# A change to a kernel

A Trainium2 kernel in Tile for eight cores. Each change is traced through the code before it is run; then its result is given, and at the end why.

## The inputs

From the reference program:

~~~python
D_MODEL = 2048
BATCH = 1
SEQ = 256
DEPTH = 2
HEAD_DIM = 64
SGU_WIDTH = D_MODEL // 2
N_SGU_HEADS = SGU_WIDTH // HEAD_DIM
SGU_HEAD_DIM = SGU_WIDTH // N_SGU_HEADS
CHUNK = 128
ATTN_WIDTH = D_MODEL - SGU_WIDTH
N_Q_HEADS = ATTN_WIDTH // HEAD_DIM
N_KV_HEADS = 4
GROUP = N_Q_HEADS // N_KV_HEADS
WINDOW = 128
BLOCK = 128
NUM_BUCKETS = 32
MAX_DISTANCE = 128
IN_WIDTH = 2 * SGU_WIDTH + N_Q_HEADS * HEAD_DIM + 2 * N_KV_HEADS * HEAD_DIM
D_FF = -(-8 * D_MODEL // (3 * 256)) * 256
EPS = 1e-6
NEG_INF = -1e30
kernel_name = "hybrid_sgu_swa_sink_trunk"
_drawn_inputs = setup_float32
def setup_float32(seed: int = 0) -> dict:
    key = jax.random.key(0)
    ks = jax.random.split(key, 20)
    f32 = jnp.float32
    nrm = lambda k, shape, sc: jax.random.normal(k, shape, f32) * sc
    gain = lambda k, shape: 1.0 + 0.02 * jax.random.normal(k, shape, f32)
    return {
        "x": jax.random.normal(ks[0], (BATCH, SEQ, D_MODEL), f32),
        "rel_bias": nrm(ks[1], (NUM_BUCKETS, N_Q_HEADS), 0.1),
        "norm1_g": gain(ks[2], (DEPTH, D_MODEL)),
        "w_in": nrm(ks[3], (DEPTH, D_MODEL, IN_WIDTH), D_MODEL ** -0.5),
        "sgu_norm_g": gain(ks[4], (DEPTH, N_SGU_HEADS, SGU_HEAD_DIM)),
        "sgu_w": nrm(ks[5], (DEPTH, N_SGU_HEADS, CHUNK, CHUNK), CHUNK ** -0.5),
        "sgu_b": gain(ks[6], (DEPTH, N_SGU_HEADS, CHUNK)),
        "q_norm_g": gain(ks[7], (DEPTH, HEAD_DIM)),
        "k_norm_g": gain(ks[8], (DEPTH, HEAD_DIM)),
        "sinks": nrm(ks[9], (DEPTH, N_Q_HEADS), 0.5),
        "out_norm_a": gain(ks[10], (DEPTH, SGU_WIDTH)),
        "out_norm_b": gain(ks[11], (DEPTH, ATTN_WIDTH)),
        "w_out": nrm(ks[12], (DEPTH, D_MODEL, D_MODEL), D_MODEL ** -0.5),
        "norm2_g": gain(ks[13], (DEPTH, D_MODEL)),
        "w_gate": nrm(ks[14], (DEPTH, D_MODEL, D_FF), D_MODEL ** -0.5),
        "w_up": nrm(ks[15], (DEPTH, D_MODEL, D_FF), D_MODEL ** -0.5),
        "w_down": nrm(ks[16], (DEPTH, D_FF, D_MODEL), D_FF ** -0.5),
    }
def setup_float32(seed=0):
    import zlib
    import numpy as np
    out = dict(_drawn_inputs(seed))
    spreads = {}
    factors = {'sgu_norm_g': 7.437,
     'sgu_b': 4.959,
     'q_norm_g': 4.72,
     'k_norm_g': 4.646,
     'out_norm_a': 3.962,
     'out_norm_b': 3.755,
     'norm2_g': 3.852,
     'sinks': 5.55}
    for name, (base, spread) in spreads.items():
        noise = np.random.default_rng([zlib.crc32(name.encode()), seed]).standard_normal(out[name].shape)
        drawn = base * np.exp(spread * noise) if base else spread * noise
        out[name] = __import__('jax').numpy.asarray(drawn.astype(out[name].dtype))
    for name, factor in factors.items():
        out[name] = (out[name] * factor).astype(out[name].dtype)
    return out
def setup_inputs():
    return {k: jnp.asarray(v).astype(jnp.bfloat16) for k, v in setup_float32(0).items()}
~~~

## The kernel

This version passes the check below. Parts that the changes do not touch are left out, as marked.

~~~python
import math
import ml_dtypes
import numpy as np
import concourse.bass as bass
from concourse import mybir
BF = mybir.dt.bfloat16
F32 = mybir.dt.float32
F16 = mybir.dt.float16
I32 = mybir.dt.int32
ACT = mybir.ActivationFunctionType
ALU = mybir.AluOpType
AX = mybir.AxisListType
NCORE = 8
D = 2048
KC = 16
DEPTH = 2
FF = 704
FG = ((0, 384), (384, 320))
EPS = 1e-6
NEG = -1e30
GRP = [list(range(8))]
RS_K, RS_M, RS_A, RS_B = 0.5904024839401245, 1594403072.0, -2.0283148808302176, 1.8489747711995892
# ... lines 23 to 38 left out
def _bucket(n):
    n = np.maximum(n, 0)
    nf = np.maximum(n, 1).astype(np.float32)
    large = 16 + (np.log(nf / np.float32(16)) / np.float32(math.log(8.0)) * np.float32(16)).astype(np.int32)
    return np.where(n < 16, n, np.minimum(large, 31))
def _onehot():
    oh = np.zeros((33, 384), np.float32)
    oh[32, :] = NEG
    for i in range(128, 256):
        oh[32, i] = 0.0
        oh[int(_bucket(np.array([255 - i]))[0]), i] = 1.0
    return oh.astype(ml_dtypes.bfloat16)
def kernel(tc, ins, outs):
# ... lines 52 to 58 left out
    scr = nc.dram_tensor("rb_scr", [2, 384], BF)
# ... lines 60 to 62 left out
    with contextlib.ExitStack() as st:
        const = st.enter_context(tc.sbuf_pool(name="const", bufs=1))
        wp = st.enter_context(tc.sbuf_pool(name="wp", bufs=1))
        sb = st.enter_context(tc.sbuf_pool(name="sb", bufs=1))
# ... lines 67 to 70 left out
        for b in range(2):
            xt = const.tile([128, D], BF, name=f"xin{b}")
            xin.append(xt)
        xres = [const.tile([128, 256], F32, name=f"xres{b}") for b in range(2)]
        xown = [const.tile([128, 256], BF, name=f"xown{b}") for b in range(2)]
        win = [wp.tile([128, KC, 512], BF, name=f"win{l}") for l in range(1)] * 2
        wo = [wp.tile([128, KC, 256], BF, name=f"wo{l}") for l in range(1)] * 2
        wg1 = wp.tile([128, KC, 320], BF, name="wg_1")
        wu1 = wp.tile([128, KC, 320], BF, name="wu_1")
        wg = [[wp.tile([128, KC, 384], BF, name=f"wg{l}_0"), wg1] for l in range(2)]
        wu = [[wp.tile([128, KC, 384], BF, name=f"wu{l}_0"), wu1] for l in range(2)]
        wd = [wp.tile([128, 6, D], BF, name="wd")] * 2
        kvo = (pid // 2) * 64
        loads = []
        def wdma(out, in_, depth=4):
            d = nc.sync.dma_start(out=out, in_=in_)
            if depth and len(loads) >= depth:
                tc.add_manual_dep(
                    d.ins, loads[-depth].ins.name,
                    mybir.DependencyInfo(mybir.DependencyClass.Sync, mybir.DependencyReason.DATA),
                    reason="bounded prefetch",
                )
            loads.append(d)
        def load_win(l, part, depth=5):
            w = ins["w_in"][l]
            for q in range(4):
                cs = slice(4 * q, 4 * q + 4)
                rows_ = w[512 * q : 512 * q + 512, :]
                rows_ = rows_.rearrange("(c p) n -> p c n", p=128)
                pieces = (
                    ((0, pid * 128 + 2048, 128), (128, kvo + 3072, 64), (192, kvo + 3328, 64)),
                    ((256, pid * 128, 128), (384, pid * 128 + 1024, 128)),
                )[part]
                for dst, off, n in pieces:
                    wdma(win[l][:, cs, dst : dst + n], rows_[:, :, bass.ds(off, n)], depth)
        def load_wo(l, depth=5):
            w = ins["w_out"][l].rearrange("(c p) n -> p c n", p=128)
            for q in range(4):
                cs = slice(4 * q, 4 * q + 4)
                wdma(wo[l][:, cs, :], w[:, cs, :], depth)
        def load_gu(l, groups=(0, 1)):
            for g in groups:
                o, n = FG[g]
                for w, t in (("w_gate", wg), ("w_up", wu)):
                    src = ins[w][l].rearrange("(c p) n -> p c n", p=128)
                    for q in range(8):
                        cs = slice(2 * q, 2 * q + 2)
                        wdma(t[l][g][:, cs, :], src[:, cs, o : o + n])
        def load_wd(l):
            if l == 0:
                nc.gpsimd.memset(wd[l][64:128, 5, :], 0.0)
            for k in range(6):
                n = 128 if k < 5 else 64
                for hf in range(2):
                    wdma(
                        wd[l][0:n, k, 1024 * hf : 1024 * hf + 1024],
                        ins["w_down"][l][128 * k : 128 * k + n, 1024 * hf : 1024 * hf + 1024],
                    )
        nc.scalar.preload_act_table(ACT.Gelu)
        def load_x(b):
            for hf in range(2):
                nc.sync.dma_start(
                    out=xin[b][:, 1024 * hf : 1024 * hf + 1024],
                    in_=x_in[0, 128 * b : 128 * b + 128, 1024 * hf : 1024 * hf + 1024],
                )
# ... lines 136 to 139 left out
        sw = const.tile([128, 4, 128], BF, name="sw")
        mask = const.tile([128, 128], BF, name="mask")
        gs = const.tile([128, 4, 64], BF, name="gs")
# ... lines 143 to 152 left out
        ident = const.tile([128, 128], BF, name="ident")
        nc.scalar.dma_start(out=ident[:], in_=c_ident[:, :])
        identh = const.tile([128, 128], F16, name="identh")
        nc.vector.tensor_copy(identh[:], ident[:])
        rows0 = const.tile([16, 128], BF, name="rows0")
        nc.scalar.dma_start(out=rows0[:], in_=ins["norm1_g"][0].rearrange("(c p) -> c p", p=128))
        oh = const.tile([33, 384], BF, name="oh")
        nc.gpsimd.dma_start(out=oh[:], in_=c_oh[:, :])
        relb = const.tile([33, 2], BF, name="relb")
        nc.vector.memset(relb[:], 1.0)
        nc.gpsimd.dma_start(out=relb[0:32, :], in_=ins["rel_bias"][:, :])
        rows = const.tile([18, 128], BF, name="rows")
# ... lines 165 to 174 left out
        anti = const.tile([128, 128], BF, name="anti")
        nc.gpsimd.dma_start(out=anti[:], in_=c_anti[:, :])
        snk = const.tile([128, 4], BF, name="snk")
        nc.gpsimd.dma_start(
            out=snk[:], in_=ins["sinks"][:, :].rearrange("l h -> (l h)").unsqueeze(0).to_broadcast([128, 4])
        )
        G = const.tile([128, 34], F32, name="G")
        Gq = const.tile([128, 2, 3], F32, name="Gq")
        gs8 = const.tile([128, 4, 64], F32, name="gs8")
        nsnk = const.tile([128, 4], F32, name="nsnk")
        rbs = const.tile([2, 384], BF, name="rbs")
        T = const.tile([128, 2, 256], BF, name="T")
        wT = const.tile([128, 4, 128], BF, name="wT")
        SQD = math.sqrt(float(D))
        def constants():
            yield "at", 3500
            yield "pe", 16
            pg0 = ptp.tile([128, 16], BF, name="pg0", tag="tp")
# ... lines 193 to 197 left out
            prb = ptp.tile([2, 384], F32, name="prb", tag="tp")
            nc.tensor.matmul(prb[:], lhsT=relb[:], rhs=oh[:], start=True, stop=True)
            yield "act", 1000
            nc.scalar.copy(rbs[:], prb[:])
            nc.scalar.dma_start(out=scr[:, :], in_=rbs[:])
            yield "at", 9300
            yield "act", 400
            nc.scalar.dma_start(out=T[:], in_=bass.AP(scr, 0, [[1, 128], [384, 2], [1, 256]]))
            yield "at", 11000
            yield "pe", 18
            pg = ptp.tile([128, 18], BF, name="pg", tag="tp")
# ... lines 209 to 211 left out
            nc.vector.tensor_scalar(out=G[:, 16:22], in0=G[:, 16:22], scalar1=SQD, scalar2=None, op0=ALU.mult)
            nc.vector.tensor_scalar(out=G[:, 22:26], in0=G[:, 22:26], scalar1=32.0, scalar2=None, op0=ALU.mult)
            nc.vector.tensor_scalar(out=G[:, 28:30], in0=G[:, 28:30], scalar1=8.0, scalar2=None, op0=ALU.mult)
            for l in range(2):
                nc.vector.tensor_copy(Gq[:, l, 0:2], G[:, 26 + l : 27 + l].to_broadcast([128, 2]))
                nc.vector.tensor_copy(Gq[:, l, 2:3], G[:, 28 + l : 29 + l])
            yield "set", "G"
            yield "at", 19200
            yield "pe", 512
            pw = ptp.tile([128, 4, 128], BF, name="pw", tag="tp")
            for i in range(4):
                nc.tensor.transpose(pw[:, i, :], sw[:, i, :], ident[:])
            yield "dve", 620
            nc.vector.tensor_tensor(out=wT[:], in0=pw[:], in1=mask[:].unsqueeze(1).to_broadcast([128, 4, 128]), op=ALU.mult)
            yield "dve", 70
            nc.vector.tensor_scalar(out=nsnk[:], in0=snk[:], scalar1=-1.0, scalar2=None, op0=ALU.mult)
            nc.gpsimd.tensor_scalar(out=gs8[:], in0=gs[:], scalar1=8.0, scalar2=None, op0=ALU.mult)
            yield "set", "W"
            yield "at", 21500
            for b in range(2):
                nc.gpsimd.tensor_copy(xres[b][:], xown[b][:])
            yield "set", "xres"
        qnz = [const.tile([128, 384], F16, name=f"qnz{b}") for b in range(2)]
        hbuf = [const.tile([128, 768], BF, name=f"h{b}") for b in range(2)]
        for b in range(2):
            nc.gpsimd.memset(qnz[b][:], 0.0)
            nc.gpsimd.memset(hbuf[b][:, 704:768], 0.0)
        mixs = [const.tile([128, 260], BF, name=f"mixs{b}") for b in range(2)]
        xs = [const.tile([128, 258], F16, name=f"xs{b}") for b in range(2)]
        part = xin
        rA = [const.tile([128, NCORE, 260], BF, name=f"rA{b}") for b in range(2)]
        rD = [const.tile([128, NCORE, 256], BF, name=f"rD{b}") for b in range(2)]
        rX = [const.tile([128, NCORE, 258], F16, name=f"rX{b}") for b in range(2)]
        fin = [const.tile([128, 256], BF, name=f"fin{b}") for b in range(2)]
        xT0 = [const.tile([128, KC, 128], F16, name=f"xT0_{b}") for b in range(2)]
        rF = [t[:].bitcast(BF).rearrange("p c t -> p (c t)").rearrange("p (r f) -> p r f", r=NCORE) for t in xT0]
        qk = [[const.tile([128, 3, 128], F16, name=f"qk{l}{b}") for b in range(2)] for l in range(2)]
        vb = [[const.tile([128, 64], BF, name=f"vb{l}{b}") for b in range(2)] for l in range(2)]
        def rstd(dst, src, n, eps=None):
            w = src.shape[1]
            xh = sb.tile([128, w], F32, name="nxh", bufs=6)
            y = sb.tile([128, w], F32, name="ny", bufs=4)
            t = sb.tile([128, w], F32, name="nt", bufs=4)
            yield "dve", 80
            nc.vector.tensor_scalar(
                out=xh[:], in0=src, scalar1=float(n * EPS) if eps is None else eps, scalar2=RS_K, op0=ALU.add, op1=ALU.mult
            )
            yield "dve", 70
            nc.vector.tensor_scalar(
                out=y[:].bitcast(I32), in0=xh[:].bitcast(I32), scalar1=-0.5, scalar2=RS_M, op0=ALU.mult, op1=ALU.add
            )
            if w == 1:
                yield "dve", 130
                nc.vector.scalar_tensor_tensor(out=t[:], in0=y[:], scalar=y[:], in1=xh[:], op0=ALU.mult, op1=ALU.mult)
            else:
                yield "dve", 70
                nc.vector.tensor_tensor(out=t[:], in0=y[:], in1=y[:], op=ALU.mult)
                yield "dve", 70
                nc.vector.tensor_tensor(out=t[:], in0=t[:], in1=xh[:], op=ALU.mult)
            yield "dve", 70
            nc.vector.scalar_tensor_tensor(out=xh[:], in0=t[:], scalar=RS_A, in1=t[:], op0=ALU.add, op1=ALU.mult)
            yield "dve", 70
            nc.vector.scalar_tensor_tensor(out=dst, in0=xh[:], scalar=RS_B, in1=y[:], op0=ALU.add, op1=ALU.mult)
        scl = [const.tile([128, 1], F32, name=f"scl{b}") for b in range(2)]
        eps = [const.tile([128, 1], F32, name=f"eps{b}") for b in range(2)]
        def set_eps(b):
            nc.vector.tensor_scalar(
                out=eps[b][:], in0=scl[b][:], scalar1=scl[b][:], scalar2=float(D * EPS), op0=ALU.mult, op1=ALU.mult
            )
        def xstat(b):
            ss = sb.tile([128, 1], F32, name=f"ss{b}", bufs=2)
            v = rX[b][:, :, 256:258].bitcast(F32).rearrange("p r o -> p o r")
            yield "dve", 85
            nc.vector.tensor_reduce(out=ss[:], in_=v, axis=AX.X, op=ALU.add)
            r = sb.tile([128, 1], F32, name=f"r{b}", bufs=2)
            yield from rstd(r[:], ss[:], D, eps=eps[b][:])
            e64 = sb.tile([128, 1], F32, name=f"e64{b}", bufs=2)
            yield "dve", 70
            nc.vector.tensor_scalar(
                out=e64[:], in0=ss[:], scalar1=eps[b][:], scalar2=64 * EPS, op0=ALU.add, op1=ALU.mult
            )
            yield "dve", 70
            nc.vector.tensor_tensor(out=scl[b][:], in0=scl[b][:], in1=r[:], op=ALU.mult)
            yield "dve", 130
            set_eps(b)
            return r, e64
        st0 = [const.tile([128, 1], F32, name=f"st0_{b}") for b in range(2)]
        hT = [const.tile([128, 6, 128], BF, name=f"hT{b}") for b in range(2)]
        XT_AT = (2800, 11000)
        QKV_AT = [5700, 7400, 8900, 10100]
        UV_AT = [13500, 15300, 16800, 18200]
        EXCH = 3300
        def start(b):
            yield "at", XT_AT[b]
            sh = sb.tile([128, 4], F32, name="sh", bufs=2)
            jk = rD[b][:].rearrange("p r f -> p (r f)")
            def sq_act(i):
                cs = slice(512 * i, 512 * i + 512)
                yield "act", 520
                nc.scalar.activation(jk[:, cs], xin[b][:, cs], ACT.Square, accum_out=sh[:, i : i + 1])
            def sq_dve(i):
                cs = slice(512 * i, 512 * i + 512)
                yield "dve", 600
                nc.vector.scalar_tensor_tensor(
                    out=jk[:, cs], in0=xin[b][:, cs], scalar=1.0, in1=xin[b][:, cs],
                    op0=ALU.mult, op1=ALU.mult, accum_out=sh[:, i : i + 1],
                )
            def second():
                yield "at", XT_AT[b] + 950
                yield from sq_dve(3)
                yield "set", ("sq", b)
            yield "spawn", second()
            yield from sq_act(0)
            yield from sq_act(1)
            yield "at", XT_AT[b] + 950
            yield from sq_act(2)
            yield "wait", ("sq", b)
            yield "dve", 70
            nc.vector.tensor_reduce(out=st0[b][:], in_=sh[:], axis=AX.X, op=ALU.add)
            yield from rstd(scl[b][:], st0[b][:], D)
            dg = [sb.tile([128, 128], BF, name=f"dg{i}", bufs=2) for i in range(2)]
            yield "dve", 100
            nc.vector.tensor_scalar(out=dg[0][:], in0=ident[:], scalar1=scl[b][:], scalar2=None, op0=ALU.mult)
            yield "dve", 130
            nc.vector.scalar_tensor_tensor(
                out=dg[1][:], in0=ident[:], scalar=scl[b][:], in1=dg[0][:], op0=ALU.mult, op1=ALU.subtract
            )
            for q in range(4):
                yield "pe", 1024
                if b == 0 and q == 2:
                    px = pz.tile([128, 4, 128], F32, name="px", tag="z1")
                elif b == 0 and q == 3:
                    px = pde.tile([128, 4, 128], F32, name="px", tag="de")
                else:
                    px = ptp.tile([128, 4, 128], F32, name="px", tag="tp")
# ... lines 347 to 354 left out
            def on_act(i0):
                yield "act", 251 * (4 - i0)
                for i in range(i0, 4):
                    c = 4 * q + i
                    nc.scalar.activation(xT0[b][:, c, :], px[:, i, :], ACT.Copy, scale=G[:, c : c + 1])
            def on_dve(n):
                yield "dve", 150 * n
                nc.vector.tensor_tensor(
                    out=xT0[b][:, 4 * q : 4 * q + n, :],
                    in0=px[:, 0:n, :],
                    in1=G[:, 4 * q : 4 * q + n].unsqueeze(2).to_broadcast([128, n, 128]),
                    op=ALU.mult,
                )
# ... lines 368 to 375 left out
        def lhs_x(b, l, c):
            if l == 0:
                return xT0[b][:, c, :]
            return rX[b][:, c // 2, (c % 2) * 128 : (c % 2) * 128 + 128]
        def stage_ab(cc, sem, l, b):
# ... lines 381 to 383 left out
                def stats():
                    rr["r"], rr["e"] = yield from xstat(b)
                    yield "set", ("r", l, b)
# ... lines 387 to 391 left out
            def mm(i, q):
                if zs[i] is None:
                    pool, tag = (pde, "de") if early else (pz, f"z{i}")
                    zs[i] = pool.tile([128, 512], F32, name=f"z{i}", tag=tag)
                for c in range(4 * q, 4 * q + 4):
                    nc.tensor.matmul(
                        zs[i][:, 0:256], lhsT=lhs_x(b, l, c), rhs=win[l][:, c, 256 * i : 256 * i + 256],
                        start=(c == 0), stop=(c == KC - 1),
                    )
            for q in range(4):
                if l == 0:
                    yield "wait", ("xt", b, q)
                    yield "at", QKV_AT[q]
                yield "pe", 4 * 256
                mm(0, q)
            if l:
                yield "wait", ("r", l, b)
                r, e64 = rr["r"][:], rr["e"][:]
            if not early:
# ... lines 411 to 423 left out
            yield from sgu(l, b, zs[1], r)
            yield "wait", ("attn", l, b)
            mx = mixs[b]
            cc.remote_dma_broadcast_einops(
                rA[b][:].bitcast(F32), mx[:].bitcast(F32), remote_sem=sem, repeat="R p f -> S p R f"
            )
            cc.wait_inc(sem, 16, acquire=[rA[b][:]])
            yield "set", ("mix", l, b)
            yield "d", EXCH
        def attention(l, b, z, r, e64):
            mx = mixs[b]
            stats = mx[:, 256:260].bitcast(F32)
            s3 = sb.tile([128, 3], F32, name="s3", bufs=2)
            j3 = sb.tile([128, 192], BF, name="j3q", bufs=2)
            yield "act", 700
            for h in (2, 0, 1):
                nc.scalar.activation(
# ... lines 441 to 443 left out
            r3 = sb.tile([128, 3], F32, name="r3", bufs=2)
# ... lines 445 to 460 left out
            if l == 0:
                yield "wait", "G"
            yield "pe", 384
            tq = ptp.tile([128, 3, 128], F16, name="tq", tag="tp")
            for i in range(3):
                nc.tensor.transpose(tq[:, i, :], qn[:, 128 * i : 128 * i + 128], identh[:])
            yield "dve", 470
            nc.vector.tensor_tensor(
                out=qk[l][b][:], in0=tq[:], in1=Gq[:, l, :].unsqueeze(2).to_broadcast([128, 3, 128]), op=ALU.mult
            )
            yield "set", ("kv", l, b)
            for j in range(b + 1):
                yield "wait", ("kv", l, j)
            if l == 0:
                yield "wait", "W"
            nk = 128 * (b + 1)
            yield "pe", 4 * nk
            sc = ptp.tile([128, 2, 256], F32, name="sc", tag="tp")
            scv = sc[:, :, 0:nk]
            nc.tensor.matmul(scv, lhsT=anti[:], rhs=T[:, :, 256 - nk : 256], start=True, stop=False, skip_group_check=True)
            for h in range(2):
                for j in range(b + 1):
                    nc.tensor.matmul(
                        sc[:, h, 128 * j : 128 * j + 128], lhsT=qk[l][b][:, h, :], rhs=qk[l][j][:, 2, :],
                        start=False, stop=(h == 1 and j == b), skip_group_check=True,
                    )
            nm = sb.tile([128, 2], F32, name="nm", bufs=2)
            yield "dve", 331 + 267 * b
            nc.vector.tensor_reduce(out=nm[:], in_=scv, axis=AX.X, op=ALU.max, negate=True)
            nm2 = sb.tile([128, 2], F32, name="nm2", bufs=2)
            yield "dve", 71
            nc.vector.tensor_tensor(out=nm2[:], in0=nm[:], in1=nsnk[:, 2 * l : 2 * l + 2], op=ALU.min)
            es = sb.tile([128, 2], F32, name="es", bufs=2)
            den = sb.tile([128, 2], F32, name="den", bufs=2)
            P = sb.tile([128, 2, 256], BF, name="P", bufs=2)
            def sink_part():
                yield "dve", 71
                nc.vector.tensor_tensor(out=es[:], in0=nm2[:], in1=nsnk[:, 2 * l : 2 * l + 2], op=ALU.subtract)
                yield "act", 95, "exp"
                nc.scalar.activation(es[:], es[:], ACT.Exp)
                yield "set", ("exp", l, b)
                yield "wait", ("P", l, b)
                yield "dve", 71
                nc.vector.tensor_tensor(out=rd[:], in0=den[:], in1=es[:], op=ALU.add)
                yield "dve", 81
                nc.vector.reciprocal(rd[:], rd[:])
                yield "set", ("rd", l, b)
            rd = sb.tile([128, 2], F32, name="rd", bufs=2)
            if l == 0 and b == 0:
                yield "wait", "gelu00"
            yield "act", 690 + 210 * b, "exp"
            for h in range(2):
                nc.scalar.activation(
                    P[:, h, 0:nk], sc[:, h, 0:nk], ACT.Exp, bias=nm2[:, h : h + 1], accum_out=den[:, h : h + 1]
                )
            yield "set", ("P", l, b)
            yield "spawn", sink_part()
            yield "pe", 256 * (b + 1)
            tp = ptp.tile([128, 2, 2, 128], BF, name="tpP", tag="tp")
            PT = sb.tile([128, 2, 2, 128], BF, name="PT", bufs=2)
# ... lines 521 to 526 left out
            pv = ptp.tile([128, 2, 64], F32, name="pv", tag="tp")
            for h in range(2):
                for j in range(b + 1):
                    nc.tensor.matmul(
                        pv[:, h, :], lhsT=PT[:, h, j, :], rhs=vb[l][j][:], start=(j == 0), stop=(j == b)
                    )
            yield "wait", ("rd", l, b)
            ob = sb.tile([128, 2, 64], BF, name="ob", bufs=2)
            yield "dve", 202
# ... lines 536 to 538 left out
            tb = ptp.tile([128, 128], BF, name="tb", tag="tp")
# ... lines 540 to 543 left out
            )
            yield "wait", ("sb", l, b)
            yield "set", ("attn", l, b)
        def norm_part(tok, o, dst):
            j1 = sb.tile([128, 128], BF, name="j1", bufs=2)
            yield "act", 300
            nc.scalar.activation(j1[:], o[:].rearrange("p h d -> p (h d)"), ACT.Square, accum_out=dst)
            yield "set", tok
        def sgu(l, b, z, r):
            mx = mixs[b]
            stats = mx[:, 256:260].bitcast(F32)
            uv = sb.tile([128, 256], BF, name=f"uv{b}")
            s2 = sb.tile([128, 2], F32, name="s2", bufs=2)
            j0 = sb.tile([128, 128], BF, name="j0", bufs=2)
            yield "act", 700, "gelu"
            nc.scalar.activation(uv[:, 128:256], z[:, 128:256], ACT.Gelu, scale=r)
            for h in range(2):
                nc.scalar.activation(
                    j0[:, 64 * h : 64 * h + 64], uv[:, 128 + 64 * h : 192 + 64 * h], ACT.Square, accum_out=s2[:, h : h + 1]
                )
            def u_part():
                yield "act", 158, "gelu"
                nc.scalar.activation(uv[:, 0:128], z[:, 0:128], ACT.Gelu, scale=r)
                if l == 0 and b == 0:
                    yield "act", 0, "exp"
                    nc.scalar.preload_act_table(ACT.Exp)
            yield "spawn", u_part()
            if l == 0 and b == 0:
                yield "set", "gelu00"
            rv = sb.tile([128, 2], F32, name="rv", bufs=2)
            yield from rstd(rv[:], s2[:], 64)
            if l == 0:
                yield "wait", "W"
            vn = sb.tile([128, 2, 64], BF, name="vn", bufs=2)
            yield "dve", 390
            for h in range(2):
                nc.vector.scalar_tensor_tensor(
                    out=vn[:, h, :], in0=uv[:, 128 + 64 * h : 192 + 64 * h], scalar=rv[:, h : h + 1],
                    in1=gs8[:, 2 * l + h, :], op0=ALU.mult, op1=ALU.mult,
                )
            yield "pe", 128
            pg2 = ptp.tile([128, 128], F32, name="pgate", tag="tp")
            for h in range(2):
                nc.tensor.matmul(pg2[:, 64 * h : 64 * h + 64], lhsT=wT[:, 2 * l + h, :], rhs=vn[:, h, :], start=True, stop=True)
            oa = sb.tile([128, 2, 64], BF, name="oa", bufs=2)
            yield "dve", 390
            for h in range(2):
                nc.vector.scalar_tensor_tensor(
                    out=oa[:, h, :], in0=pg2[:, 64 * h : 64 * h + 64], scalar=G[:, 30 + 2 * l + h : 31 + 2 * l + h],
                    in1=uv[:, 64 * h : 64 * h + 64], op0=ALU.add, op1=ALU.mult,
                )
            yield "spawn", norm_part(("sa", l, b), oa, stats[:, 0:1])
            yield "pe", 128
            ta = ptp.tile([128, 128], BF, name="ta", tag="tp")
            nc.tensor.transpose(ta[:], oa[:].rearrange("p h d -> p (h d)"), ident[:])
            yield "dve", 192
            nc.vector.tensor_scalar(
                out=mx[:, 0:128], in0=ta[:], scalar1=G[:, 22 + l : 23 + l], scalar2=None, op0=ALU.mult
            )
            yield "wait", ("sa", l, b)
        def send_x(cc, sem, b, xb, gcol, then=None):
            def sq_part():
                j3 = sb.tile([128, 256], BF, name="j3", bufs=2)
                yield "act", 400
                nc.scalar.activation(j3[:], xb[:], ACT.Square, accum_out=xs[b][:, 256:258].bitcast(F32))
                yield "set", ("sx", b, gcol)
            yield "spawn", sq_part()
            yield "pe", 256
            tx = ptp.tile([128, 2, 128], F16, name="tx", tag="tp")
            for j in range(2):
                nc.tensor.transpose(tx[:, j, :], xb[:, 128 * j : 128 * j + 128], identh[:])
            yield "dve", 335
            nc.vector.tensor_tensor(
                out=xs[b][:, 0:256].rearrange("p (j t) -> p j t", j=2),
                in0=tx[:],
                in1=G[:, gcol : gcol + 2].unsqueeze(2).to_broadcast([128, 2, 128]),
                op=ALU.mult,
            )
            yield "wait", ("sx", b, gcol)
            cc.remote_dma_broadcast_einops(
                rX[b][:].bitcast(F32), xs[b][:].bitcast(F32), remote_sem=sem, repeat="R p f -> S p R f"
            )
            cc.wait_inc(sem, 16, acquire=[rX[b][:]])
            yield "set", ("x", b, gcol - 18)
            done["x"] = True
            if then:
                yield "dve", 396
                then()
            yield "d", EXCH
        def stage_c(cc, sem, l, b):
            ss = sb.tile([128, 2], F32, name="ssab", bufs=2)
            rab = sb.tile([128, 2], F32, name="rab", bufs=2)
            rs = sb.tile([128, 1], F32, name="rs", bufs=2)
            def stats():
                yield "dve", 85
                nc.vector.tensor_reduce(
                    out=ss[:], in_=rA[b][:, :, 256:260].bitcast(F32).rearrange("p r s -> p s r"), axis=AX.X, op=ALU.add
                )
                yield from rstd(rab[:], ss[:], 1024)
                yield "dve", 70
                nc.vector.tensor_tensor(out=rs[:], in0=rab[:, 1:2], in1=scl[b][:], op=ALU.mult)
                yield "set", ("rab", l, b)
            yield "spawn", stats()
            yield "acq", "z"
            ys = [pz.tile([128, 512], F32, name=f"y{i}", tag=f"z{i}") for i in range(2)]
            t1 = sb.tile([128, 256], F32, name="t1", bufs=2)
            t2 = sb.tile([128, 256], F32, name="t2", bufs=1)
            def half0():
                yield "wait", ("rab", l, b)
                if l == 0:
                    yield "wait", "xres"
                yield "dve", 396
                nc.vector.scalar_tensor_tensor(
                    out=t1[:], in0=ys[0][:, 0:256], scalar=rab[:, 0:1], in1=xres[b][:], op0=ALU.mult, op1=ALU.add
                )
                yield "dve", 263
                nc.vector.tensor_scalar(out=t2[:], in0=t1[:], scalar1=scl[b][:], scalar2=None, op0=ALU.mult)
                yield "set", ("t2", l, b)
            for half in range(2):
                for q in range(2):
                    yield "pe", 4 * 256
                    for c in range(4 * q, 4 * q + 4):
                        nc.tensor.matmul(
                            ys[half][:, 0:256],
                            lhsT=rA[b][:, c, 128 * half : 128 * half + 128],
                            rhs=wo[l][:, 8 * half + c, :],
                            start=(c == 0),
                            stop=(c == 7),
                        )
                if half == 0:
                    yield "spawn", half0()
            if b == 1 and l + 1 < DEPTH:
                load_wo(l + 1)
                load_gu(l + 1, (0,))
            yield "rel", "z"
            yield "wait", ("t2", l, b)
            xb = sb.tile([128, 256], F16, name="xb", bufs=2)
            yield "dve", 396
            nc.vector.scalar_tensor_tensor(
                out=xb[:], in0=ys[1][:, 0:256], scalar=rs[:], in1=t2[:], op0=ALU.mult, op1=ALU.add
            )
            yield from send_x(
                cc, sem, b, xb, 18 + 2 * l,
                lambda: nc.vector.scalar_tensor_tensor(
                    out=xres[b][:], in0=ys[1][:, 0:256], scalar=rab[:, 1:2], in1=t1[:], op0=ALU.mult, op1=ALU.add
                ),
            )
        def stage_d(l, b):
            rr = {}
            def stats():
                r, _ = yield from xstat(b)
                rh = sb.tile([128, 1], F32, name="rh", bufs=4)
                yield "dve", 70
                nc.vector.tensor_scalar(out=rh[:], in0=r[:], scalar1=0.5, scalar2=None, op0=ALU.mult)
                rr["r"], rr["rh"] = r, rh
                yield "set", ("rd", l, b, "d")
            yield "spawn", stats()
            for g, (o, n) in enumerate(FG):
                pgt = pde.tile([128, 512], F32, name="pgt", tag="de")
                put = pde.tile([128, 512], F32, name="put", tag="de")
                for w, pt in ((wg, pgt), (wu, put)):
                    for c in range(KC):
                        if c % 2 == 0:
                            yield "pe", 2 * n
                        lt = rX[b][:, c // 2, (c % 2) * 128 : (c % 2) * 128 + 128]
                        nc.tensor.matmul(pt[:, 0:n], lhsT=lt, rhs=w[l][g][:, c, :], start=(c == 0), stop=(c == KC - 1))
                    if w is wg:
                        yield "spawn", silu_part(l, b, g, pt, rr, n)
                if b == 1 and g == 1 and l + 1 < DEPTH:
                    load_gu(l + 1, (1,))
                yield "spawn", h_part(l, b, g, put, o, n)
        sgs = {}
        done = {}
        warmt = const.tile([128, 512], BF, name="warmt")
        nc.vector.memset(warmt[:], 0.0)
        def silu_part(l, b, g, pt, rr, n):
            yield "wait", ("rd", l, b, "d")
            r, rh = rr["r"], rr["rh"]
            sg = sb.tile([128, 384], F32, name="sg", bufs=2)
            gr = sb.tile([128, 384], F32, name="gr", bufs=1)
            yield "act", 480
            nc.scalar.activation(sg[:, 0:n], pt[:, 0:n], ACT.Tanh, scale=rh[:])
            yield "dve", 585
            nc.vector.tensor_scalar(out=gr[:, 0:n], in0=pt[:, 0:n], scalar1=rh[:], scalar2=r[:], op0=ALU.mult, op1=ALU.mult)
            yield "dve", 469
            nc.vector.scalar_tensor_tensor(
                out=sg[:, 0:n], in0=sg[:, 0:n], scalar=1.0, in1=gr[:, 0:n], op0=ALU.add, op1=ALU.mult
            )
            sgs[l, b, g] = sg
            yield "set", ("sg", l, b, g)
        def h_part(l, b, g, put, o, n):
            yield "wait", ("sg", l, b, g)
            yield "dve", 469
            nc.vector.tensor_tensor(out=hbuf[b][:, o : o + n], in0=put[:, 0:n], in1=sgs[l, b, g][:, 0:n], op=ALU.mult)
            yield "set", ("h", l, b, g)
        def stage_e(cc, sem, l, b):
            pd = [None] * 4
            def mm(n, ks):
                if pd[n] is None:
                    pd[n] = pde.tile([128, 512], F32, name="pd", tag="de")
                for kk in ks:
                    nc.tensor.matmul(
                        pd[n][:], lhsT=hT[b][:, kk, :], rhs=wd[l][:, kk, 512 * n : 512 * n + 512],
                        start=(kk == 0), stop=(kk == 5),
                    )
            def th_group(g):
                yield "wait", ("h", l, b, g)
                yield "pe", 384
                th = ptp.tile([128, 3, 128], BF, name="th", tag="tp")
                for j in range(3):
                    nc.tensor.transpose(th[:, j, :], hbuf[b][:, 384 * g + 128 * j : 384 * g + 128 * j + 128], ident[:])
                yield "act", 480
                nc.scalar.copy(hT[b][:, 3 * g : 3 * g + 3, :], th[:])
                yield "set", ("hT", l, b, g)
            yield "spawn", th_group(0)
            yield "spawn", th_group(1)
            yield "wait", ("hT", l, b, 0)
            for n in range(4):
                yield "pe", 1536
                mm(n, (0, 1, 2))
            yield "wait", ("hT", l, b, 1)
            def evac(n):
                dst = part[b][:, 512 * n : 512 * n + 512]
                if n % 2 == 0:
                    yield "act", 620
                    nc.scalar.copy(dst, pd[n][:])
                else:
                    yield "dve", 598
                    nc.vector.tensor_copy(dst, pd[n][:])
                yield "set", ("part", l, b, n)
            for n in range(4):
                yield "pe", 1536
                mm(n, (3, 4, 5))
                yield "spawn", evac(n)
            if b == 1 and l + 1 < DEPTH:
                load_wd(l + 1)
            yield "rel", "de"
            yield "bulk", 0
            for n in range(4):
                yield "wait", ("part", l, b, n)
            cc.remote_dma_broadcast_einops(
                rD[b][:], part[b][:].rearrange("p (s f) -> p s f", s=8), remote_sem=sem, rearrange="R p S f -> S p R f"
            )
            cc.wait_inc(sem, 16, acquire=[rD[b][:]])
            yield "d", EXCH
        def stage_f(cc, sem, l, b):
            last = l + 1 == DEPTH
            if not last:
                t3 = sb.tile([128, 256], F32, name="t3", bufs=2)
                nc.gpsimd.tensor_scalar(out=t3[:], in0=xres[b][:], scalar1=scl[b][:], scalar2=None, op0=ALU.mult)
            yield "pe", 2048
            pf = ptp.tile([128, 256], F32, name="pf", tag="tp")
            for q in range(NCORE):
                nc.tensor.matmul(pf[:], lhsT=ident[:], rhs=rD[b][:, q, :], start=(q == 0), stop=(q == NCORE - 1))
            if not last:
                xb = sb.tile([128, 256], F16, name="xb", bufs=2)
                yield "dve", 396
                nc.vector.scalar_tensor_tensor(
                    out=xb[:], in0=pf[:], scalar=scl[b][:], in1=t3[:], op0=ALU.mult, op1=ALU.add
                )
                yield from send_x(
                    cc, sem, b, xb, 16,
                    lambda: nc.vector.tensor_tensor(out=xres[b][:], in0=pf[:], in1=xres[b][:], op=ALU.add),
                )
            else:
                yield "dve", 396
                nc.vector.tensor_tensor(out=fin[b][:], in0=pf[:], in1=xres[b][:], op=ALU.add)
                yield "d", 0
                cc.remote_dma_broadcast_einops(rF[b], fin[b][:], remote_sem=sem, repeat="R p f -> S p R f")
                cc.wait_inc(sem, 16, acquire=[rF[b]])
        def chain(cc, sems, b):
            yield from start(b)
            if b == 0:
                yield "wait", ("xt", 0, 2)
            if b == 1:
                load_wd(0)
# ... lines 820 to 827 left out
        def warm():
            scratch = pde.tile([128, 512], F32, name="scratch", tag="de")
            yield "at", 300
            while not done.get("x"):
                yield "pe", 256
                nc.tensor.matmul(scratch[:, 0:256], lhsT=warmt[:, 0:128], rhs=warmt[:, 0:256], start=True, stop=True)
        def drive(chains):
            th = [dict(g=c, c=(0, 1, -1, 2)[i], ready=0.0, bulk=2 * (i == 3), want=None, tok=None, step=None) for i, c in enumerate(chains)]
            free = {"pe": 0.0, "act": 0.0, "dve": 0.0}
            held, toks, table = {}, {}, "gelu"
            while th:
                best = None
                for n, x in enumerate(th):
                    if held.get(x["want"], x["c"]) != x["c"] or (x["tok"] is not None and x["tok"] not in toks):
                        continue
                    at = x["ready"] if x["tok"] is None else max(x["ready"], toks[x["tok"]])
                    if x["want"]:
                        at = max(at, toks.get(("free", x["want"]), 0.0))
                    if x["step"] is None:
                        key = (at, 0, 0, 0, n)
                    else:
                        key = (max(at, free[x["step"][0]]), 1, x["bulk"], x["c"], n)
                    if best is None or key < best[0]:
# ... lines 851 to 896 left out
                elif a == "set":
                    toks[d] = x["ready"]
                elif a == "wait":
                    x["tok"] = d
        shared = [t[:] for g in (rA, rD, rX, xT0) for t in g]
        with tc.collective(replica_groups=GRP, shared_outs=shared, sems=16) as cc:
            it = iter(cc.sems)
            sems = [[next(it) for _ in range(8)] for _ in range(2)]
            E = mybir.EngineType
# ... lines 906 to 910 left out
~~~

## The check

Each version is built for the chip and then run in the instruction-level simulator with its race detector on. The run must end, and the outputs must be finite and agree with the reference within bounds. A version can fail by a data race, a semaphore race, a deadlock, NaN or inf, wrong values, a read of memory that it has not written, or a refusal by the build. The simulator fills memory that was never written with NaN and refuses most reads of bytes that still belong to an earlier tile. Tile gives a tile its slot at its first write; tiles of one tag take their slots in the order in which the code first writes them, while other ready work may be reordered; a deadlock over slots is found when the kernel is built.

## Change 1, to the kernel above

~~~diff
--- before.py
+++ after.py
@@ -215,6 +215,7 @@
             for l in range(2):
                 nc.vector.tensor_copy(Gq[:, l, 0:2], G[:, 26 + l : 27 + l].to_broadcast([128, 2]))
                 nc.vector.tensor_copy(Gq[:, l, 2:3], G[:, 28 + l : 29 + l])
+            nc.vector.tensor_scalar(out=nsnk[:], in0=snk[:], scalar1=-1.0, scalar2=None, op0=ALU.mult)
             yield "set", "G"
             yield "at", 19200
             yield "pe", 512
@@ -223,13 +224,11 @@
                 nc.tensor.transpose(pw[:, i, :], sw[:, i, :], ident[:])
             yield "dve", 620
             nc.vector.tensor_tensor(out=wT[:], in0=pw[:], in1=mask[:].unsqueeze(1).to_broadcast([128, 4, 128]), op=ALU.mult)
-            yield "dve", 70
-            nc.vector.tensor_scalar(out=nsnk[:], in0=snk[:], scalar1=-1.0, scalar2=None, op0=ALU.mult)
             nc.gpsimd.tensor_scalar(out=gs8[:], in0=gs[:], scalar1=8.0, scalar2=None, op0=ALU.mult)
             yield "set", "W"
             yield "at", 21500
             for b in range(2):
-                nc.gpsimd.tensor_copy(xres[b][:], xown[b][:])
+                nc.gpsimd.tensor_scalar(out=xres[b][:], in0=xown[b][:], scalar1=scl[b][:], scalar2=None, op0=ALU.mult)
             yield "set", "xres"
         qnz = [const.tile([128, 384], F16, name=f"qnz{b}") for b in range(2)]
         hbuf = [const.tile([128, 768], BF, name=f"h{b}") for b in range(2)]
@@ -292,6 +291,7 @@
             )
             yield "dve", 70
             nc.vector.tensor_tensor(out=scl[b][:], in0=scl[b][:], in1=r[:], op=ALU.mult)
+            nc.gpsimd.tensor_scalar(out=xres[b][:], in0=xres[b][:], scalar1=r[:], scalar2=None, op0=ALU.mult)
             yield "dve", 130
             set_eps(b)
             return r, e64
@@ -469,10 +469,14 @@
                 out=qk[l][b][:], in0=tq[:], in1=Gq[:, l, :].unsqueeze(2).to_broadcast([128, 3, 128]), op=ALU.mult
             )
             yield "set", ("kv", l, b)
+            if l == 0:
+                if b == 0:
+                    yield "act", 0, "exp"
+                    nc.scalar.preload_act_table(ACT.Exp)
+                else:
+                    yield "wait", ("gelu", 0, 1)
             for j in range(b + 1):
                 yield "wait", ("kv", l, j)
-            if l == 0:
-                yield "wait", "W"
             nk = 128 * (b + 1)
             yield "pe", 4 * nk
             sc = ptp.tile([128, 2, 256], F32, name="sc", tag="tp")
@@ -506,8 +510,6 @@
                 nc.vector.reciprocal(rd[:], rd[:])
                 yield "set", ("rd", l, b)
             rd = sb.tile([128, 2], F32, name="rd", bufs=2)
-            if l == 0 and b == 0:
-                yield "wait", "gelu00"
             yield "act", 690 + 210 * b, "exp"
             for h in range(2):
                 nc.scalar.activation(
@@ -564,12 +566,8 @@
             def u_part():
                 yield "act", 158, "gelu"
                 nc.scalar.activation(uv[:, 0:128], z[:, 0:128], ACT.Gelu, scale=r)
-                if l == 0 and b == 0:
-                    yield "act", 0, "exp"
-                    nc.scalar.preload_act_table(ACT.Exp)
+                yield "set", ("gelu", l, b)
             yield "spawn", u_part()
-            if l == 0 and b == 0:
-                yield "set", "gelu00"
             rv = sb.tile([128, 2], F32, name="rv", bufs=2)
             yield from rstd(rv[:], s2[:], 64)
             if l == 0:
@@ -633,7 +631,7 @@
         def stage_c(cc, sem, l, b):
             ss = sb.tile([128, 2], F32, name="ssab", bufs=2)
             rab = sb.tile([128, 2], F32, name="rab", bufs=2)
-            rs = sb.tile([128, 1], F32, name="rs", bufs=2)
+            ras = sb.tile([128, 2], F32, name="ras", bufs=2)
             def stats():
                 yield "dve", 85
                 nc.vector.tensor_reduce(
@@ -641,23 +639,20 @@
                 )
                 yield from rstd(rab[:], ss[:], 1024)
                 yield "dve", 70
-                nc.vector.tensor_tensor(out=rs[:], in0=rab[:, 1:2], in1=scl[b][:], op=ALU.mult)
+                nc.vector.tensor_scalar(out=ras[:], in0=rab[:], scalar1=scl[b][:], scalar2=None, op0=ALU.mult)
                 yield "set", ("rab", l, b)
             yield "spawn", stats()
             yield "acq", "z"
             ys = [pz.tile([128, 512], F32, name=f"y{i}", tag=f"z{i}") for i in range(2)]
-            t1 = sb.tile([128, 256], F32, name="t1", bufs=2)
-            t2 = sb.tile([128, 256], F32, name="t2", bufs=1)
+            t2 = sb.tile([128, 256], F32, name="t2", bufs=2)
             def half0():
                 yield "wait", ("rab", l, b)
                 if l == 0:
                     yield "wait", "xres"
                 yield "dve", 396
                 nc.vector.scalar_tensor_tensor(
-                    out=t1[:], in0=ys[0][:, 0:256], scalar=rab[:, 0:1], in1=xres[b][:], op0=ALU.mult, op1=ALU.add
-                )
-                yield "dve", 263
-                nc.vector.tensor_scalar(out=t2[:], in0=t1[:], scalar1=scl[b][:], scalar2=None, op0=ALU.mult)
+                    out=t2[:], in0=ys[0][:, 0:256], scalar=ras[:, 0:1], in1=xres[b][:], op0=ALU.mult, op1=ALU.add
+                )
                 yield "set", ("t2", l, b)
             for half in range(2):
                 for q in range(2):
@@ -680,12 +675,12 @@
             xb = sb.tile([128, 256], F16, name="xb", bufs=2)
             yield "dve", 396
             nc.vector.scalar_tensor_tensor(
-                out=xb[:], in0=ys[1][:, 0:256], scalar=rs[:], in1=t2[:], op0=ALU.mult, op1=ALU.add
+                out=xb[:], in0=ys[1][:, 0:256], scalar=ras[:, 1:2], in1=t2[:], op0=ALU.mult, op1=ALU.add
             )
             yield from send_x(
                 cc, sem, b, xb, 18 + 2 * l,
                 lambda: nc.vector.scalar_tensor_tensor(
-                    out=xres[b][:], in0=ys[1][:, 0:256], scalar=rab[:, 1:2], in1=t1[:], op0=ALU.mult, op1=ALU.add
+                    out=xres[b][:], in0=ys[1][:, 0:256], scalar=ras[:, 1:2], in1=t2[:], op0=ALU.mult, op1=ALU.add
                 ),
             )
         def stage_d(l, b):
@@ -695,7 +690,11 @@
                 rh = sb.tile([128, 1], F32, name="rh", bufs=4)
                 yield "dve", 70
                 nc.vector.tensor_scalar(out=rh[:], in0=r[:], scalar1=0.5, scalar2=None, op0=ALU.mult)
+                r2 = sb.tile([128, 1], F32, name="r2", bufs=4)
+                yield "dve", 70
+                nc.vector.tensor_tensor(out=r2[:], in0=r[:], in1=rh[:], op=ALU.mult)
                 rr["r"], rr["rh"] = r, rh
+                sgs[l, b, "rr"] = r2
                 yield "set", ("rd", l, b, "d")
             yield "spawn", stats()
             for g, (o, n) in enumerate(FG):
@@ -720,21 +719,21 @@
             yield "wait", ("rd", l, b, "d")
             r, rh = rr["r"], rr["rh"]
             sg = sb.tile([128, 384], F32, name="sg", bufs=2)
-            gr = sb.tile([128, 384], F32, name="gr", bufs=1)
             yield "act", 480
             nc.scalar.activation(sg[:, 0:n], pt[:, 0:n], ACT.Tanh, scale=rh[:])
-            yield "dve", 585
-            nc.vector.tensor_scalar(out=gr[:, 0:n], in0=pt[:, 0:n], scalar1=rh[:], scalar2=r[:], op0=ALU.mult, op1=ALU.mult)
             yield "dve", 469
             nc.vector.scalar_tensor_tensor(
-                out=sg[:, 0:n], in0=sg[:, 0:n], scalar=1.0, in1=gr[:, 0:n], op0=ALU.add, op1=ALU.mult
+                out=sg[:, 0:n], in0=sg[:, 0:n], scalar=1.0, in1=pt[:, 0:n], op0=ALU.add, op1=ALU.mult
             )
             sgs[l, b, g] = sg
             yield "set", ("sg", l, b, g)
         def h_part(l, b, g, put, o, n):
             yield "wait", ("sg", l, b, g)
             yield "dve", 469
-            nc.vector.tensor_tensor(out=hbuf[b][:, o : o + n], in0=put[:, 0:n], in1=sgs[l, b, g][:, 0:n], op=ALU.mult)
+            nc.vector.scalar_tensor_tensor(
+                out=hbuf[b][:, o : o + n], in0=sgs[l, b, g][:, 0:n], scalar=sgs[l, b, "rr"][:], in1=put[:, 0:n],
+                op0=ALU.mult, op1=ALU.mult,
+            )
             yield "set", ("h", l, b, g)
         def stage_e(cc, sem, l, b):
             pd = [None] * 4
@@ -788,9 +787,11 @@
             yield "d", EXCH
         def stage_f(cc, sem, l, b):
             last = l + 1 == DEPTH
-            if not last:
-                t3 = sb.tile([128, 256], F32, name="t3", bufs=2)
-                nc.gpsimd.tensor_scalar(out=t3[:], in0=xres[b][:], scalar1=scl[b][:], scalar2=None, op0=ALU.mult)
+            if last:
+                iscl = sb.tile([128, 1], F32, name="iscl", bufs=2)
+                yield "dve", 70
+                nc.vector.reciprocal(iscl[:], scl[b][:])
+                nc.gpsimd.tensor_scalar(out=xres[b][:], in0=xres[b][:], scalar1=iscl[:], scalar2=None, op0=ALU.mult)
             yield "pe", 2048
             pf = ptp.tile([128, 256], F32, name="pf", tag="tp")
             for q in range(NCORE):
@@ -799,11 +800,13 @@
                 xb = sb.tile([128, 256], F16, name="xb", bufs=2)
                 yield "dve", 396
                 nc.vector.scalar_tensor_tensor(
-                    out=xb[:], in0=pf[:], scalar=scl[b][:], in1=t3[:], op0=ALU.mult, op1=ALU.add
+                    out=xb[:], in0=pf[:], scalar=scl[b][:], in1=xres[b][:], op0=ALU.mult, op1=ALU.add
                 )
                 yield from send_x(
                     cc, sem, b, xb, 16,
-                    lambda: nc.vector.tensor_tensor(out=xres[b][:], in0=pf[:], in1=xres[b][:], op=ALU.add),
+                    lambda: nc.vector.scalar_tensor_tensor(
+                        out=xres[b][:], in0=pf[:], scalar=scl[b][:], in1=xres[b][:], op0=ALU.mult, op1=ALU.add
+                    ),
                 )
             else:
                 yield "dve", 396
~~~

### Trace

1. The hunks in order.
   - `constants`: the `nsnk` op moves ahead of `yield "set", "G"`; `xres[b]` is now `xown[b]*scl[b]` on GpSimd.
   - `xstat`: a GpSimd op multiplies `xres[b]` in place by `r`.
   - `attention`: the `"W"` and `"gelu00"` waits go; an Exp preload (l=0, b=0) and a wait on `("gelu", 0, 1)` (l=0, b=1) come in.
   - `sgu`: the preload and `"gelu00"` go; `u_part` sets `("gelu", l, b)`.
   - `stage_c`: `ras` [128,2] replaces `rs`; `t1` goes; `t2` gets two buffers; `then` writes `xres` from `t2`.
   - `stage_d`, `silu_part`, `h_part`: `r2` is added, `gr` goes, and the factor moves to the last product.
   - `stage_f`: `t3` goes, the last layer divides by `scl`, and `then` multiplies `pf` by `scl`.

2. Is the algebra kept through a layer? Write s for `scl`. Before, `xres` = x, `t1` = x + a, `t2` = s·t1, `xb` = s(x+a+c), `xres` = x+a+c. After, `xres` = s·x, and `ras` = `rab`·s. So `t2` = y0·rab0·s + s·x = s(x+a), `xb` = y1·rab1·s + `t2`, and `then` gives `xres` = s(x+a+c). `xb` matches the old one, and `xres` is exactly s times the old one.

3. Does that invariant survive a change of `scl`? `scl` is rewritten only by `out=scl[b][:], in0=scl[b][:], in1=r[:]` in `xstat`, among the printed lines after `start`. The added line, next to it, multiplies `xres[b]` by the same `r[:]`. Trips per b: `stage_d` at l=0, `stage_ab` at l=1, `stage_d` at l=1. Three updates of `scl`, three of `xres`. In `stage_f` at l=0, `xb` = pf·s + `xres` and `then` repeats the sum into `xres`. At l=1, `iscl` = 1/s and `xres·iscl` is the plain residual before `fin = pf + xres`. The start value of s is near 1/sqrt(2048) = 0.022, so the reciprocal is finite and fp32 loses nothing of note.

4. Could an `xstat` multiply be emitted before `then()` writes `xres`? In `stage_c` it would then lose a factor r. `send_x` sets `("x", b, gcol - 18)`, then does `yield "dve", 396`, `then()`, `yield "d", EXCH`, and only then returns. `stage_c` and `stage_f` reach it by `yield from`, and both `stats` generators are defined inside the following stages. The rest of `chain` is left out; in printed lines no consumer of the `"x"` token appears. With stages run one after another, `then()` precedes the multiply in traced order, and Tile's dependency on `xres[b]` across DVE and GpSimd orders the instructions.

5. Who writes `scl[b]` before `constants` reads it at `yield "at", 21500`? `start(b)` does, through `rstd(scl[b][:], st0[b][:], D)`. For b=1 it starts at 11000: Square steps of 520 on ACT, one of 600 on DVE at 11950, a reduce of 70, then five small DVE steps. Even with chain 0 preferred, that falls near 13000 to 14000, some 7000 before 21500. `drive` is partly left out, but its printed key orders by time first. Could the `scl` read come too late instead, after the first `xstat`? `half0` at l=0 has `yield "wait", "xres"`, and the first `xstat` follows the exchange fed by `half0`, so `xres` starts from the first `scl`.

6. Attention without `"W"`: what did that token cover? `wT`, `nsnk` and `gs8`. `attention` uses `nsnk` in `nm2` and `es`; its write now stands before `yield "set", "G"`, and attention at l=0 waits on `"G"` before `tq`. `snk` has its DMA traced earlier, so the DVE read carries a wait for it. `T` is loaded before `"G"` as well. `wT` and `gs8` are read in `sgu`, which keeps its own `if l == 0: yield "wait", "W"`. Every printed reader remains covered.

7. Do the new tokens make a cycle? `attention(0, 1)` waits on `("gelu", 0, 1)`, set by `u_part` of `sgu(0, 1)`. `stage_ab` runs `yield from sgu(...)` before `yield "wait", ("attn", l, b)`, and `sgu` reaches `yield "spawn", u_part()` after the Gelu and Square steps alone, ahead of its `"W"` wait. `u_part` awaits nothing. `attention(0, 0)` waits only on `("kv", 0, 0)`, so chain 0 gains no dependence on chain 1. No printed line still waits on `"gelu00"`. Lines 411 to 423 of `stage_ab` are left out, so what precedes `sgu` there cannot be checked.

8. Does attention running ahead of `pw` tie up the `tp` slots? In `attention` each `tp` tile is read out before the next is needed: `tq` by the `qk` op, `sc` by the max and Exp, then `tpP`, `pv`, `tb`. The release of `sc` needs DVE and ACT results only, none from a later `tp` tile. `pw` is released by the mask product. In `stage_f`, `pf` stays open across `tx`, so the two need a `tp` slot each; its last reader `then` reads `pf`, `scl` and `xres`. No loop of releases is found.

9. Does the early Exp preload leave Gelu with the wrong table? On this, the Trainium skill's page "ScalarE: Activation LUTs" says that an absent function yields garbage without a fault, but that a load is normally placed before each activation needing one. At l=1 Gelu follows the Exp steps of l=0 with no explicit Gelu preload printed, so a table change is left to that mechanism in both versions. The moved preload shifts when loads occur.

10. MLP algebra: old h = (1+tanh)·pt·rh·r·put. New `sg` = (1+tanh)·pt, and h = `sg`·r2·put with `r2` = r·rh. Equal. `sgs[l, b, "rr"]` is stored before `("rd", l, b, "d")`; `silu_part` waits on that and sets `("sg", ...)`, on which `h_part` waits. The string key cannot meet g = 0 or 1.

11. Operand rules. The Trainium skill's "PSUM — Partial Sum Buffer" allows a VectorE instruction one PSUM tensor input and bars GpSimd from PSUM. `sg`/`pt`, `sgs`/`put`, `ys[0]`/`xres`, `ys[1]`/`t2` and `pf`/`xres` each have one PSUM member. The GpSimd ops touch `xown`, `xres`, `r`, `scl`, `iscl`, all SBUF, in the form the removed `t3` op had. In-place outputs match their inputs element for element, fp32.

12. Slots: `t2` lives until `then`, with two buffers for b=0 and b=1; the l=1 tile takes a slot whose `then` was traced a layer earlier. `r2` has four buffers for four uses. No name `rs`, `t1`, `t3` or `gr` remains in printed use. Removed tiles outweigh the added ones.

13. Weighing: the riskiest new access is the read of `scl[b]` for `xres` in `constants`, closed by the `rstd(scl[b][:], ...)` line in `start`, with `half0`'s `"xres"` wait on the other side. The hidden lines of `stage_ab`, `chain` and `drive` keep some doubt over tokens and order. The forecast is that the version passes.

Verdict before the run: it passes the check (chance of passing: 86 in 100).

### Result

The version read memory that it had not written, or went out of bounds.

~~~text
concourse.bass_interp.WorkerFailure: Worker process crashed during simulation: 1 (exit code 1), 2 (exit code 1), 3 (exit code 1), 4 (exit code 1), 5 (exit code 1), 6 (exit code 1), 7 (exit code 1), 8 (exit code 1)
Worker 1 raised RuntimeError: Attempt to read data for sbuf tensor uv0_545 (id: 92) accessed memory that's uninitialized
(The other workers' errors are in this exception's `raised`, and on stderr.)
~~~

## Trying a fix

The message names only `uv0_545` (id 92): a read of `uv0` before its bytes were written. In `sgu`, columns 128:256 are written before `u_part` is spawned; columns 0:128 come only from the Gelu in `u_part`. The `oa` op reads `uv[:, 64 * h : 64 * h + 64]`, exactly those columns, with no token between. Before, the `"W"` wait in `attention` likely held Exp back; `"gelu00"` stood ahead of the first Exp too, and the preload behind that Gelu. Change 1 removes both and lets `attention` take an `"exp"` step early; `drive`, partly left out, likely then puts the `"gelu"` step of `u_part` after `oa`. Tile cannot order a read behind a write traced later. `sgu` must wait on the existing `("gelu", l, b)`, at both layers and blocks. Before `pg2` is best: no `tp` slot is held meanwhile. The other printed spawned producers are awaited.

~~~diff
--- before.py
+++ after.py
@@ -580,4 +580,5 @@
                     in1=gs8[:, 2 * l + h, :], op0=ALU.mult, op1=ALU.mult,
                 )
+            yield "wait", ("gelu", l, b)
             yield "pe", 128
             pg2 = ptp.tile([128, 128], F32, name="pgate", tag="tp")
~~~

Both `oa` ops are now traced after the Gelu that fills columns 0:128, so Tile sees the dependency. `u_part` waits on no token and is spawned before the new wait, so no token cycle arises. The patch adds no tile and holds no `tp` slot across the wait. What remains is a different interleaving in the hidden part of `drive`, or a second fault in the rescaled residual or the slots that this early crash hid. A pass is likely. Chance of passing: 87 in 100.

The patched version passed the check.

The run confirms that waiting on `("gelu", l, b)` cures the read at `oa`; the patched version was not run on a chip. The `pg2` matmuls, which read `wT` and `vn` alone, are now traced after the u Gelu too, a small loss of freedom in emission. No run shows `drive`'s choice, which the try guessed from left-out lines. "Change 1 removes both" is inexact: the Exp preload moves into `attention`.

## Why change 1 failed

The deciding rule comes from Tile: dependencies follow traced order, so a read traced before its write does not wait for it; the write waits for the read instead.

What protected the `oa` line before the change was emission order alone. The likely reason, since `drive` is partly left out, is that the wait on `"W"` in `attention`, which change 1 removes too, held back the first Exp.

A chip would be harmed by this order: `oa` would multiply by stale bytes and the Gelu result would arrive after its only use.

The trace in hindsight. Step 7 went wrong. It examined the new token only for cycles and closed `u_part` with "`u_part` awaits nothing", without asking who waits for `u_part`. Of the printed lines only `attention(0, 1)` waits on `("gelu", 0, 1)`; in the failing version `sgu` never waits for its own spawned writer. The `oa` line reading `uv[:, 64 * h : 64 * h + 64]` shows the gap before any run. The same read stands without a token in the kernel before the change.

Step 9 looked at the moved preload only for table contents and for when loads occur. It left out that the third item in `yield "act", 158, "gelu"` and the `table` variable in `drive` suggest that `drive` keeps track of the table of ACT steps, so that moving the preload can change the emission order.

The algebra of steps 2, 3 and 10 recounts correctly. Step 7's "waits only on `("kv", 0, 0)`" also leaves out `"G"`, `("rd", 0, 0)` and `("sb", 0, 0)`, though chain 0 still gains no printed wait on chain 1. Step 13 was wrong to call the `scl[b]` read the riskiest access and to forecast a pass: the patched version leaves that read as it was and passes. The trace named no second fault, and the run of the patched version shows none.

To carry over. Where a change can alter the order in which generators are stepped, as by moving an activation-table switch or dropping a token, check for each tile a spawned part writes that its reader is bound to be traced after that write, for example by a wait on a token set after it; the order that the stepping happens to give is no guard.
